# A change to a kernel

A Trainium2 kernel in raw Bass. Each change is traced through the code before it is run; then its result is given, and at the end why.

## The inputs

From the reference program:

~~~python
D_MODEL = 1024
BATCH = 1
SEQ = 1024
DEPTH = 1
HEAD_DIM = 64
Q_BLOCK = 128
EPS = 1e-6
A_HEADS = 8
A_W = A_HEADS * HEAD_DIM
B_HEADS = 8
B_W = B_HEADS * HEAD_DIM
B_Q_RANK = 256
B_KV_RANK = 128
IDX_HEADS = 8
IDX_DIM = 32
IDX_TOPK_MAX = 256
C_GROUPS = ((128, 1), (512, 4), (2048, 16))
C_HEADS_PER_GROUP = 4
C_HEADS = C_HEADS_PER_GROUP * len(C_GROUPS)
C_W = C_HEADS * HEAD_DIM
IN_WIDTHS = (A_W, A_W, A_W, A_HEADS, A_W,
             B_Q_RANK, B_KV_RANK, IDX_DIM, IDX_HEADS, B_W,
             C_W, C_W, C_W, C_W,
             D_MODEL, D_MODEL, D_MODEL)
D_IN = sum(IN_WIDTHS)
kernel_name = "hybrid_fox_dsa_dilated_gated"
F32 = jnp.float32
_drawn_inputs = setup_inputs
def setup_inputs(seed: int = 0) -> dict:
    key = jax.random.key(seed)
    ks = jax.random.split(key, 16)
    nrm = lambda k, shape, fan_in: jax.random.normal(k, shape, F32) * (fan_in ** -0.5)
    return {
        "x": jax.random.normal(ks[0], (BATCH, SEQ, D_MODEL), F32),
        "norm_g": 1.0 + 0.05 * jax.random.normal(ks[1], (DEPTH, D_MODEL), F32),
        "w_in": nrm(ks[2], (DEPTH, D_MODEL, D_IN), D_MODEL),
        "b_forget": 1.0 + 0.5 * jax.random.normal(ks[3], (DEPTH, A_HEADS), F32),
        "g_cq": 1.0 + 0.05 * jax.random.normal(ks[4], (DEPTH, B_Q_RANK), F32),
        "w_uq": nrm(ks[5], (DEPTH, B_Q_RANK, B_W), B_Q_RANK),
        "w_uq_idx": nrm(ks[6], (DEPTH, B_Q_RANK, IDX_HEADS * IDX_DIM), B_Q_RANK),
        "g_ckv": 1.0 + 0.05 * jax.random.normal(ks[7], (DEPTH, B_KV_RANK), F32),
        "w_ukv": nrm(ks[8], (DEPTH, B_KV_RANK, 2 * HEAD_DIM), B_KV_RANK),
        "w_a": nrm(ks[9], (DEPTH, A_W, D_MODEL), A_W),
        "w_b": nrm(ks[10], (DEPTH, B_W, D_MODEL), B_W),
        "w_c": nrm(ks[11], (DEPTH, C_W, D_MODEL), C_W),
        "w_o": nrm(ks[12], (DEPTH, D_MODEL, D_MODEL), D_MODEL),
        "final_g": 1.0 + 0.05 * jax.random.normal(ks[13], (D_MODEL,), F32),
    }
def setup_inputs(seed=0):
    import zlib
    import numpy as np
    out = dict(_drawn_inputs(seed))
    spreads = {}
    factors = {'g_ckv': 6.884}
    for name, (base, spread) in spreads.items():
        noise = np.random.default_rng([zlib.crc32(name.encode()), seed]).standard_normal(out[name].shape)
        drawn = base * np.exp(spread * noise) if base else spread * noise
        out[name] = __import__('jax').numpy.asarray(drawn.astype(out[name].dtype))
    for name, factor in factors.items():
        out[name] = (out[name] * factor).astype(out[name].dtype)
    return out
~~~

## The kernel

This version passes the check below. Parts that the changes do not touch are left out, as marked.

~~~python
from contextlib import ExitStack
import numpy as np
import concourse.bass as bass
from concourse import mybir
P = 128
D = 1024
T = 1024
KC = D // P
TB = T // P
HALF = 512
HD = 64
A_HEADS, B_HEADS, C_HEADS, IDX_HEADS = 8, 8, 12, 8
IDX_DIM = 32
TOPK = 256
ROUNDS = TOPK // 8
EPS = 1e-6
SCALE = HD ** -0.5
C_GROUPS = ((128, 1), (512, 4), (2048, 16))
NEG = -1e30
CAUSAL = -1e38
TAKEN = -3e38
SELECT_US = {"c": (0.9, 2.2), "c_merge": (2.0, 0.0), "a": (0.0, 3.2)}
WIDTHS = (("qa", 512), ("ka", 512), ("va", 512), ("fa", 8), ("za", 512), ("cq", 256), ("ckv", 128), ("kidx", 32),
          ("widx", 8), ("zb", 512), ("qc", 768), ("kc", 768), ("vc", 768), ("zc", 768), ("ga", D), ("gb", D), ("gc", D))
COL, at = {}, 0
for _n, _w in WIDTHS:
    COL[_n] = at
    at += _w
F32, F32R, BF16 = mybir.dt.float32, mybir.dt.float32r, mybir.dt.bfloat16
ALU = mybir.AluOpType
ACTF = mybir.ActivationFunctionType
RAW = 3
SPL = 3
PTS = {"a": 4, "b": 2, "c": 4}
LOW = 32
ROWS = LOW + C_HEADS
NCH = {"a": 4, "b": 4, "c": 6}
def c_slope(h):
    return float(np.float32(2.0 ** (-8.0 * (h + 1) / C_HEADS)))
def build_plan():
    plan, uses, blocks = [], [0] * 4, []
    count = {"ring": 0, "tp": 0, "hs": 0, "S": 0, "L": 0, "unit": 0, "z": 0, "bp": 0, "qk": 0}
    tiles, unit_of_tp, units_seen = {}, [], []
    def use(b):
        uses[b] += 1
        return b, uses[b] - 1
    def ring():
        count["ring"] += 1
        return use(2 + count["ring"] % 2)
    def nxt(name, n=1):
        count[name] += n
        return count[name] - n
    def step(kind, **kw):
        plan.append((kind, kw))
        return kw
    later, defer = [], [False]
    def flush_later():
        while later:
            later.pop(0)()
    def tile_pieces(kind, c, src, chunks=KC, **kw):
# ... lines 61 to 75 left out
        for base in range(0, chunks, 4):
# ... lines 77 to 87 left out
    def tile(*args, **kw):
        for _ in tile_pieces(*args, **kw):
            pass
    fill, owed = [], [0.0]
    def pump(pieces):
        owed[0] += pieces
        while owed[0] >= 1 and fill:
            owed[0] -= 1
            flush_later()
            try:
                next(fill[0])
            except StopIteration:
                fill.pop(0)
                owed[0] += 1
        if not fill:
            owed[0] = 0.0
    def flush():
        while fill:
            pump(1)
        flush_later()
    def softmax_run(units, before, rate):
        n = len(units)
        defer[0] = True
# ... lines 111 to 132 left out
                plan.append(("turn", x))
            flush_later()
        defer[0] = False
    def pair_run(units, before, rate):
        n = len(units)
        defer[0] = True
        for s in range(n + 1):
            for f in before.get(s, []):
                f()
            if s < n:
                x = units[s]
                x["slots"] = 2 if x["W"] > HALF else 1
                x.update(S=nxt("S", x["slots"]), L=nxt("L", 2), unit=nxt("unit"))
                units_seen.append(x)
                plan.append(("logits", x))
            if s:
                x = units[s - 1]
                parts = [(hh, c) for hh in range(2) for c in range(x["W"] // P)]
                x["groups"] = []
                for g0 in range(0, len(parts), 4):
                    x["groups"].append(dict(use=ring(), tp=nxt("tp"), parts=parts[g0:g0 + 4]))
                    unit_of_tp.append(x)
                plan.append(("turn", x))
            if s < n:
                plan.append(("exp", units[s]))
            pump(rate)
            flush_later()
            if s:
                x["pv"] = ring()
                plan.append(("pv", x))
            pump(rate)
            flush_later()
        defer[0] = False
    def attend(br, after):
        units, before = [], {}
        for ch in range(NCH[br]):
            def v_turns(ch=ch):
                flush()
                for half in range(2):
                    tiles["V" + br, ch, half] = ring()
                    step("v_turn", br=br, ch=ch, half=half, use=tiles["V" + br, ch, half])
                fill.extend(qkv(br, ch + 1) if ch + 1 < NCH[br] else after())
            at = len(units)
            before.setdefault(at, []).append(v_turns)
            if br == "a":
                def bcast(ch=ch):
                    for th in range(2):
                        for h in (2 * ch, 2 * ch + 1):
                            tiles["negc", h, th] = ring()
                            step("c_bcast", h=h, th=th, u=tiles["negc", h, th])
                before.setdefault(at, []).append(bcast)
            for b in range(TB):
                W = {0: P * min(b + 1, 2), 1: P * (b % 2 + 1), 2: P}[ch // 2] if br == "c" else P * (b + 1)
                units.append(dict(br=br, ch=ch, b=b, W=W))
        pair_run(units, before, 0.8)
        flush()
    def qkv(br, ch):
        return [tile_pieces(w + br, ch, "h") for w in "qkv"]
    def share_turns(br):
        for half in range(2):
            step("share_turn", br=br, half=half, use=ring(), hs=nxt("hs"))
# ... lines 194 to 225 left out
    def project(kind, c, th):
        step(kind, c=c, th=th, u=ring(), hs=nxt("hs"))
        low[kind, c] = count["hs"]
# ... lines 229 to 245 left out
        for half in range(2):
# ... lines 247 to 250 left out
    pump(1)
    share_turns("c")
    step("phase", name="c_merge")
    flush()
    step("phase", name="a")
    attend("a", lambda: [])
    step("phase", name="b")
    share_turns("a")
# ... lines 259 to 270 left out
    for half in range(2):
        for cc in range(KC):
# ... lines 273 to 275 left out
def hybrid_layer_kernel(nc, x, norm_g, w_in, b_forget, g_cq, w_uq, w_uq_idx, g_ckv, w_ukv, w_a, w_b, w_c, w_o, final_g,
                        out):
    plan, blocks, info = build_plan()
    tiles, units = info["tiles"], info["units"]
    with ExitStack() as ctx:
        def sb(name, shape, dt=F32, es=ctx):
            return es.enter_context(nc.sbuf_tensor(name, shape, dt))
        def psum(name, cols):
            return ctx.enter_context(nc.psum_tensor(name, [P, cols], F32))
        def sem(name):
            return ctx.enter_context(nc.semaphore(name))
# ... lines 287 to 305 left out
        top8 = sb("top8", [P, 8])
# ... lines 307 to 309 left out
        qs = sb("qs", [P, B_HEADS // 2])
        def at(kib, name, shape, dt=F32):
            with ExitStack() as es:
                if kib:
                    sb(name + "_below", [P, int(kib * 256)], F32, es)
                return sb(name, shape, dt, es)
# ... lines 316 to 328 left out
        Y = {"c": at(0, "yc", [P, 6, T]), "a": at(0, "ya", [P, 4, T]), "b": at(64, "yb", [P, 4, T])}
        Q = {"c": [at(k, f"qc{k}", [P, T]) for k in (24, 36)],
             "a": [at(k, f"qa{k}", [P, 2, T], F32R) for k in (80, 16)]}
        K = {"c": [at(k, f"kc{k}", [P, T]) for k in (28, 40)],
             "a": [at(k, f"ka{k}", [P, 2, T], F32R) for k in (88, 56)]}
        V = {"c": [at(k, f"vc{k}", [P, TB, P]) for k in (32, 44)], "a": [at(k, f"va{k}", [P, TB, P]) for k in (68, 24)],
             "b": at(96, "vb", [P, TB, HD], F32R)}
        VT = {"c": at(48, "vtc", [P, T]), "a": at(72, "vta", [P, T])}
        PR = {"c": at(52, "pc", [P, 2, 2 * P]), "a": at(28, "pa", [P, 2, T]), "b": at(32, "pb", [P, 2, T])}
        PT = {"c": at(54, "ptc", [P, 4, 4, P]), "a": at(36, "pta", [P, 4, 4, P]), "b": at(40, "ptb", [P, 2, 2, 4, P], F32R)}
        bmc = at(62, "bmc", [P, 2, 2 * P])
        negc, selA = at(44, "negc", [P, 2, T]), at(52, "selA", [ROWS, A_HEADS, P], F32R)
        khb, qb, srow = at(80, "khb", [P, 2, T], F32R), at(88, "qb", [P, 2, T], F32R), at(76, "srow", [P, T])
        statT, natS = at(24, "statT", [8, 3, T]), at(36, "natS", [P, TB, 3, 2, 4])
# ... lines 343 to 345 left out
        YH = {"c": at(0, "ych", [P, 6, T], F32R), "a": at(0, "yah", [P, 4, T], F32R), "b": at(64, "ybh", [P, 4, T], F32R)}
        YL = {"c": at(24, "ycl", [P, 6, T], F32R), "a": at(16, "yal", [P, 4, T], F32R), "b": at(0, "ybl", [P, 4, T], F32R)}
# ... lines 348 to 353 left out
        fg, junk_o = score[:, 0:D], score[:, D:2 * D]
        bank = [psum(f"bank{i}", HALF) for i in range(4)]
        slot = [psum(f"slot{i}", T) for i in range(2)]
        banks8 = [bank[0][:], bank[1][:], bank[2][:], bank[3][:], slot[0][:, 0:HALF], slot[0][:, HALF:T],
                  slot[1][:, 0:HALF], slot[1][:, HALF:T]]
        qb_dram = nc.dram_tensor("qb_scratch", [B_HEADS, P, T], F32R, kind="Internal").ap()
        kb_dram = nc.dram_tensor("kb_scratch", [P, 2, T], F32R, kind="Internal").ap()
        vb_dram = nc.dram_tensor("vb_scratch", [P, 2, TB, HD], F32R, kind="Internal").ap()
        m_dram = nc.dram_tensor("merged_scratch", [KC, P, T], F32, kind="Internal").ap()
# ... lines 363 to 369 left out
        bank_free = [sem(f"bank_free{i}") for i in range(4)]
        slot_full, slot_free, logit_ready = sem("slot_full"), sem("slot_free"), sem("logit_ready")
        high_ready, low_ready = sem("high_ready"), sem("low_ready")
        pool_consts, pool_causal, pool_srow = sem("pool_consts"), sem("pool_causal"), sem("pool_srow")
# ... lines 374 to 380 left out
        v_high, p_high = sem("v_high"), sem("p_high")
        kv_spilled, q_spilled = sem("kv_spilled"), sem("q_spilled")
        relu_used, score_done = sem("relu_used"), sem("score_done")
        bias_ready, sel_ready = sem("bias_ready"), sem("sel_ready")
        share_diff, share_exp, share_ready = sem("share_diff"), sem("share_exp"), sem("share_ready")
        z_tanh, z_mul, mixed = sem("z_tanh"), sem("z_mul"), sem("mixed")
        kv_in, qb_in = sem("kv_in"), [sem(f"qb_in{i}") for i in range(2)]
# ... lines 388 to 392 left out
        def full(eng, u):
            eng.wait_ge(bank_full[u[0]], u[1] + 1)
        def freed(eng, u):
            eng.wait_ge(bank_free[u[0]], u[1] + 1)
        def claim(pe, u):
            if u[1]:
                pe.wait_ge(bank_free[u[0]], u[1])
        def phase_end(eng, name, k):
            if name == "pool":
                eng.sem_inc(ended[name], 1)
            else:
                eng.drain().then_inc(ended[name], 1)
            if name != "pe":
                for other in ended:
                    if other != name:
                        eng.wait_ge(ended[other], k)
        def block_done(eng, n):
            if blocks[n]["last"]:
                full(eng, blocks[n]["done"])
            else:
                eng.wait_ge(w_used, sum(not b["last"] for b in blocks[:n + 1]))
        loads, arrived = [], [0] * RAW
        for n, b in enumerate(blocks):
            rows = slice(b.get("base", 0) * P, (b.get("base", 0) + b["nk"]) * P)
            kind, c = b["kind"], b["c"]
            def cols(w, col, width=P):
                return w[rows, col:col + width].rearrange("(k p) c -> p k c", p=P)
# ... lines 420 to 430 left out
        def v_tokens(br, ch, t, b):
            g = ch // 2 if br == "c" else 0
            if g == 1:
                return t.rearrange("q (x r) -> q r x", r=4)[:, b // 2, (b % 2) * P:(b % 2 + 1) * P]
            return t[:, b * P:(b + 1) * P]
        def score_of(i):
            o = P * i * (i + 1) // 2
            return score[:, o:o + P * (i + 1)]
        def heads(u):
            return (u["hh"],) if u["br"] == "b" else (0, 1)
        def logit_bias(u, hh):
            if u["br"] == "a":
                return negc[:, hh, 0:u["W"]]
            if u["br"] == "b":
                return score_of(u["b"])
            return bmc[:, hh, 0:P] if u["ch"] // 2 == 2 else bmc[:, hh, 2 * P - u["W"]:2 * P]
        def stats_of(u, hh):
            if u["br"] == "c":
                h4 = 2 * (u["ch"] % 2) + hh
                return stat[:, u["ch"] // 2, u["b"], 0, h4:h4 + 1], stat[:, u["ch"] // 2, u["b"], 1, h4:h4 + 1]
            k, h = logit_of(u, hh) % 8, 2 * u["ch"] + hh
            return nmax[:, k:k + 1], den[:, u["b"], h:h + 1]
        def logit_of(u, hh):
            return u["L"] if u["br"] == "b" else u["L"] + hh
        def slot_of(u, hh):
            if u["br"] == "b":
                return u["S"], slot[u["S"] % 2][:, 0:u["W"]]
            if u["slots"] == 2:
                return u["S"] + hh, slot[(u["S"] + hh) % 2][:, 0:u["W"]]
            return u["S"], slot[u["S"] % 2][:, hh * HALF:hh * HALF + u["W"]]
        def last_slot(u):
            return u["S"] + u.get("slots", 1) - 1
        steps = {}
        for kind, a in plan:
# ... lines 465 to 478 left out
        def turned_room(eng, grp):
            pts = PTS[info["unit_of_tp"][grp["tp"]]["br"]]
            if grp["tp"] >= pts:
                full(eng, info["unit_of_tp"][grp["tp"] - pts]["pv"])
# ... lines 483 to 509 left out
        def _(pool):
            g = nc.gpsimd
            chain = [0]
            def then(ins):
                chain[0] += 1
                ins.then_inc(pool_consts, 1)
                pool.wait_ge(pool_consts, chain[0])
# ... lines 517 to 538 left out
            def load_first_sums(branches):
                for c in range(2):
                    pool.wait_ge(m_stored[c], 16 * (KC // 2) * branches)
                    pool.dma_start(ms[:, c, :], m_dram[c]).then_inc(m_loaded[c], 16)
            k = 0
            for kind, a in plan:
                if kind == "phase":
                    k += 1
                    if a["name"] == "c":
                        pool.wait_ge(kv_spilled, 32)
                        pool.wait_ge(q_spilled, 32 * B_HEADS)
                        for i in range(2, TB):
                            pool.wait_ge(score_done, i - 1)
                            m = score_of(i)[:, P * i:P * (i + 1)]
                            g.affine_select(m, m, [[-1, P]], ALU.is_ge, CAUSAL, base=0,
                                            channel_multiplier=1).then_inc(pool_causal, 1)
                    if k > 1:
                        phase_end(pool, "pool", k - 1)
                    if a["name"] == "c":
                        g.iota(srow[:], [[1, T]], base=0, channel_multiplier=-1,
                               allow_small_or_imprecise_dtypes=True).then_inc(pool_srow, 1)
                    if a["name"] == "b":
                        pool.dma_start(khb[:], kb_dram).then_inc(kv_in, 16)
# ... lines 562 to 570 left out
                elif kind == "rms_sum" and a["name"] == "cq":
                    pool.wait_ge(pw_high, 1)
                    g.tensor_tensor(uq_hl[:, 1], uq_raw[:], uq_hl[:, 0].bitcast(F32), ALU.subtract).then_inc(pw_low, 1)
                    g.tensor_tensor(ix_hl[:, 1], ix_raw[:], ix_hl[:, 0].bitcast(F32), ALU.subtract).then_inc(pw_low, 1)
                    for r, s in ((0, 0), (1, 0), (2, 1)):
                        ins = g.tensor_tensor(ukv_hl[:, 1, r, :], ukv_raw[:, s, :], ukv_hl[:, 0, r, :].bitcast(F32),
# ... lines 577 to 619 left out
        def _(pe):
            def split_product(out_, wh, wl, mh, ml, start, stop):
                pe.matmul(out_, wh, mh, start=start, stop=False)
                pe.matmul(out_, wh, ml, start=False, stop=False)
                return pe.matmul(out_, wl, mh, start=False, stop=stop)
            k = 0
            for kind, a in plan:
# ... lines 627 to 702 left out
                elif kind == "i_dots":
# ... lines 704 to 708 left out
                    W = (a["i"] + 1) * P
# ... lines 710 to 851 left out
                    pe.matmul(bank[u[0]][:], s[:, 2 * a["c"]:2 * a["c"] + 2, :].rearrange("p h d -> p (h d)"),
                              shares[z][:, th * HALF:(th + 1) * HALF], start=True, stop=True).then_inc(bank_full[u[0]], 1)
                elif kind == "final":
                    for b in range(4):
                        pe.wait_ge(bank_free[b], a["uses"][b])
                    pe.wait_ge(slot_free, a["S"])
                    for half in range(2):
                        if half == 0:
# ... lines 860 to 862 left out
                        for cc, tb in order:
                            if half == 0 and tb == 0:
                                pe.wait_ge(m_low, cc + 1)
                                pe.wait_ge(w_low, a["first"] + cc + 1)
                            if half == 1 and cc == 0:
                                pe.wait_ge(o_free, tb + 1)
                                if tb == 0:
                                    pe.wait_ge(w_low, a["first"] + 2 * KC)
# ... lines 871 to 877 left out
        def _(act):
            A = nc.scalar.activation
            chain = [0]
            done = [0]
            def then(ins):
                chain[0] += 1
                ins.then_inc(act_chain, 1)
                act.wait_ge(act_chain, chain[0])
# ... lines 886 to 896 left out
                            block_done(act, n - SPL)
                        dst, src = w_hl[:, n % SPL, 0, 0:b["nk"], :], w_raw[:, n % RAW, 0:b["nk"], :]
                    A(dst, src, ACTF.Copy).then_inc(w_high, 1)
            k = 0
            for kind, a in plan:
                if kind == "phase":
                    k += 1
# ... lines 904 to 915 left out
                elif kind == "x_turn":
                    full(act, a["use"])
                    A(hs[:, 0, a["kc"], a["th"] * HALF:(a["th"] + 1) * HALF], bank[a["use"][0]][:], ACTF.Copy,
                      scale=gn[:, a["kc"]:a["kc"] + 1]).then_inc(high_ready, 1)
                elif kind == "block":
                    if a["th"] == 0:
                        split_high(min(a["n"] + SPL, info["first_wo"]))
                elif kind in ("cq", "ckv", "small"):
                    th = a["th"]
                    full(act, a["u"][th])
                    dst = small[:] if kind == "small" else c_raw[a["c"]][:]
                    A(dst[:, th * HALF:(th + 1) * HALF], bank[th][:], ACTF.Copy).then_inc(bank_free[th], 1)
                elif kind == "rms_sum":
                    for c in range(a["n"]):
# ... lines 930 to 993 left out
                elif kind == "i_dots":
# ... lines 995 to 997 left out
                    W = (a["i"] + 1) * P
# ... lines 999 to 1058 left out
                elif kind == "turn":
                    for grp in a["groups"]:
# ... lines 1061 to 1067 left out
                        else:
                            A(PT[a["br"]][:, grp["tp"] % 4, 0:n, :].rearrange("p c q -> p (c q)"), bank[b][:, 0:n * P],
                              ACTF.Copy).then_inc(bank_free[b], 1)
                elif kind == "pv":
                    br, ch, b = a["br"], a["ch"], a["b"]
# ... lines 1073 to 1080 left out
                    else:
                        y = v_tokens(br, ch, y, b)
                    A(y, src, ACTF.Copy).then_inc(bank_free[a["pv"][0]], 1)
                elif kind == "stat_turn":
                    full(act, a["use"])
                    g, half = a["g"], a["half"]
                    y, src = statT[:, g, :], bank[a["use"][0]][0:8, :]
# ... lines 1088 to 1092 left out
                    else:
                        y = y.rearrange("q (u c) -> q c u", c=16)[:, 8 * half:8 * half + 8, :]
                        src = src.rearrange("q (c u) -> q c u", c=8)
                    A(y, src, ACTF.Copy).then_inc(bank_free[a["use"][0]], 1)
                elif kind == "stat_back":
                    full(act, a["use"])
                    A(natS[:].rearrange("p i g a h -> p (i g a h)"), bank[a["use"][0]][:, 0:TB * 24],
                      ACTF.Copy).then_inc(bank_free[a["use"][0]], 1)
                    act.wait_ge(share_diff, 1)
                    A(eS[:], eS[:], ACTF.Exp).then_inc(share_exp, 1)
# ... lines 1103 to 1108 left out
                elif kind == "z":
                    br, c, th = a["br"], a["c"], a["th"]
                    full(act, a["u"][th])
                    if c:
                        act.wait_ge(low_ready, split_of[br, c - 1, th] + 1)
                    A(tm[:, 2 * th, :], bank[th][:], ACTF.Tanh, scale=0.5).then_inc(z_tanh, 1)
                elif kind == "z_split":
                    th = a["th"]
# ... lines 1117 to 1134 left out
                elif kind == "final":
                    for cc in range(KC):
                        if cc >= KC - 2:
                            A(hs[:, 0, cc, :], mT[:, cc, :], ACTF.Copy, scale=0.25).then_inc(m_high, 1)
                        split_high(a["first"] + cc + 1)
                    act.wait_ge(m_low, KC)
                    split_high(a["first"] + 2 * KC)
                    for b in range(TB):
                        act.wait_ge(res_ready, b + 1)
                        A(junk_o, xo[b], ACTF.Square, accum_out=ssq[:, b:b + 1]).then_inc(o_ssq, 1)
                        act.wait_ge(o_var, b + 1)
                        A(rstd[:, 1, b:b + 1], rstd[:, 0, b:b + 1], ACTF.Sqrt).then_inc(o_root, 1)
        @block.vector
        def _(dve):
# ... lines 1149 to 1151 left out
            def then(ins):
                chain[0] += 1
                ins.then_inc(dve_chain, 1)
                dve.wait_ge(dve_chain, chain[0])
            def split_low(upto):
                while done[0] < min(upto, len(blocks)):
                    n = done[0]
                    b = blocks[n]
                    done[0] += 1
                    dve.wait_ge(w_high, n + 1)
                    if b["kind"] == "wo":
                        hi, lo = wo_hl[b["half"]][:, 0, b["c"], :], wo_hl[b["half"]][:, 1, b["c"], :]
                        src = w_raw[:, n % RAW].rearrange("p k c -> p (k c)")
                    else:
                        hi, lo = w_hl[:, n % SPL, 0, 0:b["nk"], :], w_hl[:, n % SPL, 1, 0:b["nk"], :]
                        src = w_raw[:, n % RAW, 0:b["nk"], :]
                    v.tensor_tensor(lo, src, hi.bitcast(F32), ALU.subtract).then_inc(w_low, 1)
            rounds = [(i, r) for i in range(2, TB) for r in range(ROUNDS)]
            credit, at_round = [0.0], [0]
            def select(us):
                credit[0] += us
                while at_round[0] < len(rounds):
                    i, r = rounds[at_round[0]]
                    cost = 2 * P * (i + 1) / 960 + 0.2
                    if credit[0] < cost:
                        return
                    credit[0] -= cost
                    at_round[0] += 1
                    if r == 0:
                        dve.wait_ge(pool_causal, i - 1)
                    then(v.max(top8[:], score_of(i)))
                    then(v.match_replace(score_of(i), top8[:], score_of(i), TAKEN))
                    if r == ROUNDS - 1:
                        then(v.tensor_scalar(score_of(i), score_of(i), 0.66 * TAKEN, NEG, ALU.is_ge, ALU.mult))
                        dve.wait_ge(pool_srow, 1)
                        then(v.scalar_tensor_tensor(score_of(i), score_of(i), float(-P * i), srow[:, 0:P * (i + 1)],
                                                    ALU.add, ALU.add))
            def low_of(dst, src, hi):
                v.tensor_tensor(dst, src, hi.bitcast(F32), ALU.subtract).then_inc(low_ready, 1)
            def zero_rows(rows):
                v.tensor_scalar(rows[:].rearrange("p (i t) -> p i t", t=P), ident[0:ROWS, :].unsqueeze(1).to_broadcast(
                    [ROWS, TB, P]), 0.0, None, ALU.mult).then_inc(rows_zero, 1)
            def spread(to, heads):
                d = to.shape[2]
                then(v.tensor_copy(to[:], ident[0:ROWS, 0:heads].unsqueeze(2).to_broadcast([ROWS, heads, d])))
                v.tensor_copy(to[LOW:LOW + heads], ident[LOW:LOW + heads, LOW:LOW + heads].unsqueeze(2).to_broadcast(
                    [heads, heads, d])).then_inc(sel_ready, 1)
            def m_split_low(cc):
                dve.wait_ge(m_high, cc + 1)
                v.scalar_tensor_tensor(hs[:, 1, cc, :], mT[:, cc, :], 0.25, hs[:, 0, cc, :].bitcast(F32), ALU.mult,
                                       ALU.subtract).then_inc(m_low, 1)
            rate = (0.0, 0.0)
            k = 0
            for kind, a in plan:
                if kind == "phase":
                    k += 1
                    if a["name"] == "b":
                        select(1e9)
                    if k > 1:
                        phase_end(dve, "dve", k - 1)
                    if a["name"] == "x":
# ... lines 1213 to 1216 left out
                        for th in range(2):
                            hb = slice(4 * th, 4 * th + 4)
                            dve.wait_ge(ssq_ready, th + 1)
                            v.tensor_scalar(rstd[:, 0, hb], ssq[:, hb], 1.0 / D, EPS, ALU.mult, ALU.add).then_inc(var_ready, 1)
                            dve.wait_ge(root_ready, th + 1)
                            then(v.reciprocal(rstd[:, 2, hb], rstd[:, 1, hb]))
                            for i in range(4 * th, 4 * th + 4):
                                v.tensor_scalar(xn[:, i, :], xn[:, i, :], rstd[:, 2, i:i + 1], None,
                                                ALU.mult).then_inc(x_scaled, 1)
                        dve.wait_ge(consts_in, 64)
                    rate = SELECT_US.get(a["name"], (0.0, 0.0))
                    if a["name"] == "a":
                        spread(selA, A_HEADS)
                    if a["name"] == "c_stats":
# ... lines 1231 to 1234 left out
                elif kind == "x_turn":
# ... lines 1236 to 1238 left out
                    v.scalar_tensor_tensor(hs[:, 1, a["kc"], ts], bank[b][:], gn[:, a["kc"]:a["kc"] + 1],
                                           hs[:, 0, a["kc"], ts].bitcast(F32), ALU.mult,
                                           ALU.subtract).then_inc(bank_free[b], 1)
                    if a["hs"] == 2 * KC - 1:
                        for x_turn in steps["x_turn"]:
                            freed(dve, x_turn["use"])
                        dve.sem_inc(low_ready, 2 * KC)
                elif kind == "block":
                    if a["th"] == 0:
                        split_low(min(a["n"] + SPL, info["first_wo"]))
                    select(rate[0])
                elif kind == "rms_sum":
                    width = P * a["n"]
                    for th, u in enumerate(a["u"]):
                        full(dve, u)
                        v.tensor_scalar(c_tmp[:, 0, th * HALF:(th + 1) * HALF], bank[u[0]][:], 1.0 / width, EPS, ALU.mult,
                                        ALU.add).then_inc(rms_var, 1)
                    n0 = 2 * (a["name"] == "ckv")
                    dve.wait_ge(rms_root, n0 + 2)
# ... lines 1258 to 1261 left out
                elif kind == "rms_norm":
                    for c in range(a["n"]):
                        ch = a["first_chunk"] + c
                        v.scalar_tensor_tensor(c_raw[ch][:], c_raw[ch][:], gq[:, ch:ch + 1], c_tmp[:, 0, :], ALU.mult,
                                               ALU.mult).then_inc(rms_y, 1)
                    dve.wait_ge(rms_y, a["first_chunk"] + a["n"])
                    for c in range(a["n"]):
# ... lines 1269 to 1274 left out
                elif kind == "forget":
# ... lines 1276 to 1278 left out
                    v.tensor_tensor_scan(c_raw[0][0:A_HEADS, :], mn, c_tmp[0:A_HEADS, 0, :], 0.0, ALU.add,
                                         ALU.subtract).then_inc(cum_ready, 1)
                    dve.wait_ge(cum_high, 1)
                    v.tensor_tensor(rowsT[LOW:LOW + A_HEADS, :], c_raw[0][0:A_HEADS, :], rowsT[0:A_HEADS, :].bitcast(F32),
                                    ALU.subtract).then_inc(cum_low, 1)
                    dve.wait_ge(kidx_high, 1)
                    v.tensor_tensor(kidx_hl[64:128, :], small[64:128, :], kidx_hl[64:128, :].bitcast(F32),
# ... lines 1286 to 1322 left out
                elif kind == "i_dots":
# ... lines 1324 to 1326 left out
                    if a["h"] == 0:
                        v.tensor_scalar(score_of(i), relu_t[:, a["n"] % 2, 0:W], w, None, ALU.mult).then_inc(relu_used, 1)
                    else:
                        dve.wait_ge(relu_used, a["n"] - 5)
                        v.scalar_tensor_tensor(score_of(i), relu_t[:, a["n"] % 2, 0:W], w, score_of(i), ALU.mult,
                                               ALU.add).then_inc(relu_used, 1)
                    if a["h"] == IDX_HEADS - 1:
                        dve.wait_ge(relu_used, a["n"] + 1)
# ... lines 1335 to 1346 left out
                elif kind == "turn":
                    for grp in a["groups"] if a["br"] == "b" else []:
                        b, n = grp["use"][0], grp["nc"]
                        if a["br"] == "b":
                            dve.wait_ge(p_high, grp["bp"] + 1)
                            hi, lo = (PT["b"][:, grp["tp"] % 2, part, 0:n, :].rearrange("p c q -> p (c q)") for part in range(2))
                            v.tensor_tensor(lo, bank[b][:, 0:n * P], hi.bitcast(F32), ALU.subtract).then_inc(bank_free[b], 1)
                    select(rate[1])
                elif kind == "stat_back":
                    freed(dve, a["use"])
                    nm = [natS[:, :, g, 0, :] for g in range(3)]
# ... lines 1358 to 1382 left out
                elif kind == "z":
# ... lines 1384 to 1386 left out
                    dve.wait_ge(z_tanh, a["zn"] + 1)
                    v.scalar_tensor_tensor(z, z, 1.0, bank[th][:], ALU.add, ALU.mult).then_inc(bank_free[th], 1)
                    freed(dve, a["u"][th])
                    sh = a["share"]
# ... lines 1391 to 1438 left out
_INS = ["x", "norm_g", "w_in", "b_forget", "g_cq", "w_uq", "w_uq_idx", "g_ckv", "w_ukv", "w_a", "w_b", "w_c", "w_o",
        "final_g"]
_OUTS = [((1, T, D), "float32")]
def kernel(**inputs):
# ... lines 1443 to 1448 left out
    for name in _INS:
        a = _np.ascontiguousarray(inputs[name])
        arrays[f"in_{name}_dram"] = a
        args.append(nc.dram_tensor(f"in_{name}_dram", a.shape, _mybir.dt.from_np(a.dtype), kind="ExternalInput").ap())
    for i, (shape, dtype) in enumerate(_OUTS):
        dt = _mybir.dt.from_np(_np.dtype(dtype))
        args.append(nc.dram_tensor(f"out_{i}_dram", shape, dt, kind="ExternalOutput").ap())
# ... lines 1456 to 1459 left out
~~~

## The check

Each version is built for the chip and then run in the instruction-level simulator with its race detector on. The run must end, and the outputs must be finite and agree with the reference within bounds. A version can fail by a data race, a semaphore race, a deadlock, NaN or inf, wrong values, a read of memory that it has not written, or a refusal by the build. The simulator fills memory that was never written with NaN and refuses most reads of bytes that still belong to an earlier tile. The race detector takes semaphore waits and drains, with what follows from them, as order. Queue order serves between TensorE's matmuls and transposes, except in the row-tile case below; on another engine it does not order a compute instruction's write after an earlier compute instruction's read, whatever the distance. It also counts as data races, when nothing orders them, two engines on one PSUM bank and 32-partition quadrant, reads included; two matmuls from different row tiles of one tiling mode into one bank and quadrant; and two Pool instructions in which different Q7 cores both read or both write the same 16 partitions, the cores being counted from each operand's start partition. A wait on an engine's compute instruction covers its earlier compute instructions. Most reads of SBUF or PSUM bytes last written under another tensor's name are refused, padding included.

## Change 1, to the kernel above

~~~diff
--- before.py
+++ after.py
@@ -12,14 +12,13 @@
 A_HEADS, B_HEADS, C_HEADS, IDX_HEADS = 8, 8, 12, 8
 IDX_DIM = 32
 TOPK = 256
-ROUNDS = TOPK // 8
+PICKS = 6
+BY_ACT = (4, 5)
 EPS = 1e-6
 SCALE = HD ** -0.5
 C_GROUPS = ((128, 1), (512, 4), (2048, 16))
 NEG = -1e30
 CAUSAL = -1e38
-TAKEN = -3e38
-SELECT_US = {"c": (0.9, 2.2), "c_merge": (2.0, 0.0), "a": (0.0, 3.2)}
 WIDTHS = (("qa", 512), ("ka", 512), ("va", 512), ("fa", 8), ("za", 512), ("cq", 256), ("ckv", 128), ("kidx", 32),
           ("widx", 8), ("zb", 512), ("qc", 768), ("kc", 768), ("vc", 768), ("zc", 768), ("ga", D), ("gb", D), ("gc", D))
 COL, at = {}, 0
@@ -27,13 +26,14 @@
     COL[_n] = at
     at += _w
 F32, F32R, BF16 = mybir.dt.float32, mybir.dt.float32r, mybir.dt.bfloat16
+F16, I32, U8 = mybir.dt.float16, mybir.dt.int32, mybir.dt.uint8
 ALU = mybir.AluOpType
 ACTF = mybir.ActivationFunctionType
 RAW = 3
 SPL = 3
 PTS = {"a": 4, "b": 2, "c": 4}
 LOW = 32
-ROWS = LOW + C_HEADS
+ROWS = P
 NCH = {"a": 4, "b": 4, "c": 6}
 def c_slope(h):
     return float(np.float32(2.0 ** (-8.0 * (h + 1) / C_HEADS)))
@@ -133,6 +133,12 @@
                 plan.append(("turn", x))
             flush_later()
         defer[0] = False
+    picking = [("bit", n) for n in range(32)] + [("bound", 0), ("count", 0)]
+    picking += [(kind, i) for i in range(2, TB) for kind in ("ties", "mask")]
+    def pick():
+        if picking:
+            kind, n = picking.pop(0)
+            step(kind, n=n)
     def pair_run(units, before, rate):
         n = len(units)
         defer[0] = True
@@ -155,6 +161,8 @@
                 plan.append(("turn", x))
             if s < n:
                 plan.append(("exp", units[s]))
+                if units[s]["br"] == "c" and s % 3 == 2:
+                    pick()
             pump(rate)
             flush_later()
             if s:
@@ -251,7 +259,15 @@
     pump(1)
     share_turns("c")
     step("phase", name="c_merge")
+    pieces = 0
+    while fill:
+        pump(1)
+        pieces += 1
+        if pieces % 2 == 0:
+            pick()
     flush()
+    while picking:
+        pick()
     step("phase", name="a")
     attend("a", lambda: [])
     step("phase", name="b")
@@ -336,6 +352,10 @@
         VT = {"c": at(48, "vtc", [P, T]), "a": at(72, "vta", [P, T])}
         PR = {"c": at(52, "pc", [P, 2, 2 * P]), "a": at(28, "pa", [P, 2, T]), "b": at(32, "pb", [P, 2, T])}
         PT = {"c": at(54, "ptc", [P, 4, 4, P]), "a": at(36, "pta", [P, 4, 4, P]), "b": at(40, "ptb", [P, 2, 2, 4, P], F32R)}
+        idle_out, ties = at(96, "idle_out", [P, T], BF16), at(96, "ties", [P, T], F16)
+        idle_out8, state = at(71, "idle_out8", [P, 6 * P], U8), at(71.75, "state", [P, 10, PICKS], I32)
+        bits, cand, keep, pos, val, thr, over, above, carry, need = (state[:, i, :] for i in range(10))
+        pos, val, thr, over, need = (t.bitcast(F32) for t in (pos, val, thr, over, need))
         bmc = at(62, "bmc", [P, 2, 2 * P])
         negc, selA = at(44, "negc", [P, 2, T]), at(52, "selA", [ROWS, A_HEADS, P], F32R)
         khb, qb, srow = at(80, "khb", [P, 2, T], F32R), at(88, "qb", [P, 2, T], F32R), at(76, "srow", [P, T])
@@ -354,8 +374,8 @@
         fg, junk_o = score[:, 0:D], score[:, D:2 * D]
         bank = [psum(f"bank{i}", HALF) for i in range(4)]
         slot = [psum(f"slot{i}", T) for i in range(2)]
-        banks8 = [bank[0][:], bank[1][:], bank[2][:], bank[3][:], slot[0][:, 0:HALF], slot[0][:, HALF:T],
-                  slot[1][:, 0:HALF], slot[1][:, HALF:T]]
+        banks8 = [slot[0][:, 0:HALF], slot[0][:, HALF:T], slot[1][:, 0:HALF], slot[1][:, HALF:T],
+                  bank[2][:], bank[3][:], bank[0][:], bank[1][:]]
         qb_dram = nc.dram_tensor("qb_scratch", [B_HEADS, P, T], F32R, kind="Internal").ap()
         kb_dram = nc.dram_tensor("kb_scratch", [P, 2, T], F32R, kind="Internal").ap()
         vb_dram = nc.dram_tensor("vb_scratch", [P, 2, TB, HD], F32R, kind="Internal").ap()
@@ -381,6 +401,7 @@
         v_high, p_high = sem("v_high"), sem("p_high")
         kv_spilled, q_spilled = sem("kv_spilled"), sem("q_spilled")
         relu_used, score_done = sem("relu_used"), sem("score_done")
+        cand_ready, act_counted, dve_counted = sem("cand_ready"), sem("act_counted"), sem("dve_counted")
         bias_ready, sel_ready = sem("bias_ready"), sem("sel_ready")
         share_diff, share_exp, share_ready = sem("share_diff"), sem("share_exp"), sem("share_ready")
         z_tanh, z_mul, mixed = sem("z_tanh"), sem("z_mul"), sem("mixed")
@@ -555,7 +576,7 @@
                     if k > 1:
                         phase_end(pool, "pool", k - 1)
                     if a["name"] == "c":
-                        g.iota(srow[:], [[1, T]], base=0, channel_multiplier=-1,
+                        g.iota(srow[:], [[1, T]], base=P - T, channel_multiplier=-1,
                                allow_small_or_imprecise_dtypes=True).then_inc(pool_srow, 1)
                     if a["name"] == "b":
                         pool.dma_start(khb[:], kb_dram).then_inc(kv_in, 16)
@@ -852,8 +873,6 @@
                     pe.matmul(bank[u[0]][:], s[:, 2 * a["c"]:2 * a["c"] + 2, :].rearrange("p h d -> p (h d)"),
                               shares[z][:, th * HALF:(th + 1) * HALF], start=True, stop=True).then_inc(bank_full[u[0]], 1)
                 elif kind == "final":
-                    for b in range(4):
-                        pe.wait_ge(bank_free[b], a["uses"][b])
                     pe.wait_ge(slot_free, a["S"])
                     for half in range(2):
                         if half == 0:
@@ -864,6 +883,9 @@
                             if half == 0 and tb == 0:
                                 pe.wait_ge(m_low, cc + 1)
                                 pe.wait_ge(w_low, a["first"] + cc + 1)
+                            if half == 0 and cc == 0 and tb >= 4:
+                                b = (2, 3, 0, 1)[tb - 4]
+                                pe.wait_ge(bank_free[b], a["uses"][b])
                             if half == 1 and cc == 0:
                                 pe.wait_ge(o_free, tb + 1)
                                 if tb == 0:
@@ -1081,6 +1103,13 @@
                     else:
                         y = v_tokens(br, ch, y, b)
                     A(y, src, ACTF.Copy).then_inc(bank_free[a["pv"][0]], 1)
+                elif kind == "bit":
+                    act.wait_ge(cand_ready, a["n"] + 1)
+                    for j in BY_ACT:
+                        W = P * (j + 3)
+                        ins = A(idle_out[:, 0:W], score_of(j + 2), ACTF.Sign, bias=cand[:, j:j + 1].bitcast(F32), scale=-1.0,
+                                accum_out=val[:, j:j + 1])
+                    ins.then_inc(act_counted, 1)
                 elif kind == "stat_turn":
                     full(act, a["use"])
                     g, half = a["g"], a["half"]
@@ -1166,26 +1195,30 @@
                         hi, lo = w_hl[:, n % SPL, 0, 0:b["nk"], :], w_hl[:, n % SPL, 1, 0:b["nk"], :]
                         src = w_raw[:, n % RAW, 0:b["nk"], :]
                     v.tensor_tensor(lo, src, hi.bitcast(F32), ALU.subtract).then_inc(w_low, 1)
-            rounds = [(i, r) for i in range(2, TB) for r in range(ROUNDS)]
-            credit, at_round = [0.0], [0]
-            def select(us):
-                credit[0] += us
-                while at_round[0] < len(rounds):
-                    i, r = rounds[at_round[0]]
-                    cost = 2 * P * (i + 1) / 960 + 0.2
-                    if credit[0] < cost:
-                        return
-                    credit[0] -= cost
-                    at_round[0] += 1
-                    if r == 0:
-                        dve.wait_ge(pool_causal, i - 1)
-                    then(v.max(top8[:], score_of(i)))
-                    then(v.match_replace(score_of(i), top8[:], score_of(i), TAKEN))
-                    if r == ROUNDS - 1:
-                        then(v.tensor_scalar(score_of(i), score_of(i), 0.66 * TAKEN, NEG, ALU.is_ge, ALU.mult))
-                        dve.wait_ge(pool_srow, 1)
-                        then(v.scalar_tensor_tensor(score_of(i), score_of(i), float(-P * i), srow[:, 0:P * (i + 1)],
-                                                    ALU.add, ALU.add))
+            def next_bit(n):
+                if n == 0:
+                    dve.wait_ge(pool_causal, PICKS)
+                    for j in range(PICKS):
+                        W = P * (j + 3)
+                        v.memset(thr[:, j:j + 1], float(W - 2 * TOPK + 1 if j in BY_ACT else W - TOPK))
+                    v.memset(cand, 0).then_inc(cand_ready, 1)
+                    return
+                dve.wait_ge(act_counted, n)
+                dve.wait_ge(dve_counted, n)
+                then(v.tensor_tensor(over, val, thr, ALU.subtract))
+                if n == 1:
+                    then(v.tensor_scalar(pos, over, 0.5, None, ALU.is_lt))
+                    then(v.tensor_scalar(keep, over, 0.5, None, ALU.is_ge))
+                    then(v.tensor_scalar(bits, keep, 31, None, ALU.logical_shift_left))
+                else:
+                    then(v.scalar_tensor_tensor(keep, over, 0.5, pos, ALU.is_lt, ALU.is_equal))
+                    then(v.copy_predicated(bits, keep, cand))
+                if n < 32:
+                    v.tensor_scalar(cand, bits, 1 << (31 - n), None, ALU.bitwise_or).then_inc(cand_ready, 1)
+            def count(j, op):
+                W = P * (j + 3)
+                return v.tensor_scalar(idle_out8[:, 0:W] if W <= 6 * P else idle_out[:, 0:W], score_of(j + 2),
+                                       cand[:, j:j + 1].bitcast(F32), None, op, ALU.add, accum_out=val[:, j:j + 1])
             def low_of(dst, src, hi):
                 v.tensor_tensor(dst, src, hi.bitcast(F32), ALU.subtract).then_inc(low_ready, 1)
             def zero_rows(rows):
@@ -1200,13 +1233,10 @@
                 dve.wait_ge(m_high, cc + 1)
                 v.scalar_tensor_tensor(hs[:, 1, cc, :], mT[:, cc, :], 0.25, hs[:, 0, cc, :].bitcast(F32), ALU.mult,
                                        ALU.subtract).then_inc(m_low, 1)
-            rate = (0.0, 0.0)
             k = 0
             for kind, a in plan:
                 if kind == "phase":
                     k += 1
-                    if a["name"] == "b":
-                        select(1e9)
                     if k > 1:
                         phase_end(dve, "dve", k - 1)
                     if a["name"] == "x":
@@ -1224,7 +1254,6 @@
                                 v.tensor_scalar(xn[:, i, :], xn[:, i, :], rstd[:, 2, i:i + 1], None,
                                                 ALU.mult).then_inc(x_scaled, 1)
                         dve.wait_ge(consts_in, 64)
-                    rate = SELECT_US.get(a["name"], (0.0, 0.0))
                     if a["name"] == "a":
                         spread(selA, A_HEADS)
                     if a["name"] == "c_stats":
@@ -1246,7 +1275,6 @@
                 elif kind == "block":
                     if a["th"] == 0:
                         split_low(min(a["n"] + SPL, info["first_wo"]))
-                    select(rate[0])
                 elif kind == "rms_sum":
                     width = P * a["n"]
                     for th, u in enumerate(a["u"]):
@@ -1351,7 +1379,54 @@
                             dve.wait_ge(p_high, grp["bp"] + 1)
                             hi, lo = (PT["b"][:, grp["tp"] % 2, part, 0:n, :].rearrange("p c q -> p (c q)") for part in range(2))
                             v.tensor_tensor(lo, bank[b][:, 0:n * P], hi.bitcast(F32), ALU.subtract).then_inc(bank_free[b], 1)
-                    select(rate[1])
+                elif kind == "bit":
+                    next_bit(a["n"])
+                    dve.wait_ge(cand_ready, a["n"] + 1)
+                    for j in range(PICKS):
+                        if j not in BY_ACT:
+                            ins = count(j, ALU.is_lt)
+                    ins.then_inc(dve_counted, 1)
+                elif kind == "bound":
+                    next_bit(32)
+                    then(v.tensor_scalar(above, bits, 0xFFFF, None, ALU.bitwise_and))
+                    then(v.tensor_scalar(above, above, 1.0, None, ALU.add))
+                    then(v.tensor_scalar(carry, above, 16, None, ALU.logical_shift_right))
+                    then(v.tensor_scalar(keep, bits, 16, None, ALU.logical_shift_right))
+                    then(v.tensor_tensor(carry, carry, keep, ALU.add))
+                    then(v.tensor_scalar(above, above, 0xFFFF, None, ALU.bitwise_and))
+                    then(v.scalar_tensor_tensor(above, carry, 16, above, ALU.logical_shift_left, ALU.bitwise_or))
+                    then(v.tensor_scalar(keep, bits, 31, None, ALU.logical_shift_right))
+                    v.tensor_copy(cand, bits)
+                    then(v.tensor_copy(carry, above))
+                    v.copy_predicated(cand, keep, above)
+                    then(v.copy_predicated(carry, keep, bits))
+                    for j in range(PICKS):
+                        ins = count(j, ALU.is_gt)
+                    then(ins)
+                elif kind == "count":
+                    own = slice(BY_ACT[0], BY_ACT[-1] + 1)
+                    then(v.tensor_scalar(keep[:, own], val[:, own], TOPK - 0.5, None, ALU.is_gt))
+                    then(v.copy_predicated(cand[:, own], keep[:, own], carry[:, own]))
+                    then(v.tensor_scalar(above, cand, 0x7F800000, None, ALU.bitwise_and))
+                    then(v.scalar_tensor_tensor(cand.bitcast(F32), above.bitcast(F32), 0.0, cand.bitcast(F32), ALU.is_gt,
+                                                ALU.mult))
+                    for j in range(PICKS):
+                        ins = count(j, ALU.is_gt)
+                    then(ins)
+                    then(v.tensor_scalar(need, val, -1.0, float(TOPK), ALU.mult, ALU.add))
+                elif kind == "ties":
+                    i, j, W = a["n"], a["n"] - 2, P * (a["n"] + 1)
+                    edge, t = cand[:, j:j + 1].bitcast(F32), ties[:, 0:W]
+                    then(v.tensor_scalar(t, score_of(i), edge, None, ALU.is_equal))
+                    then(v.tensor_tensor_scan(t, t, t, 0.0, ALU.add, ALU.max))
+                    then(v.tensor_scalar(t, t, need[:, j:j + 1], None, ALU.is_gt))
+                elif kind == "mask":
+                    i, j, W = a["n"], a["n"] - 2, P * (a["n"] + 1)
+                    edge, t = cand[:, j:j + 1].bitcast(F32), ties[:, 0:W]
+                    then(v.scalar_tensor_tensor(t, score_of(i), edge, t, ALU.is_equal, ALU.mult))
+                    then(v.scalar_tensor_tensor(score_of(i), score_of(i), edge, t, ALU.is_lt, ALU.add))
+                    dve.wait_ge(pool_srow, 1)
+                    then(v.scalar_tensor_tensor(score_of(i), score_of(i), NEG, srow[:, T - W:T], ALU.mult, ALU.add))
                 elif kind == "stat_back":
                     freed(dve, a["use"])
                     nm = [natS[:, :, g, 0, :] for g in range(3)]
~~~

### Trace

1. Hunks in order.
- Constants: `ROUNDS`, `TAKEN`, `SELECT_US` go; `PICKS = 6`, `BY_ACT = (4, 5)`, F16/I32/U8 arrive; `ROWS` goes from 44 to 128 (`selA`, `zero_rows`, `spread`).
- Plan: `picking` holds 32 "bit", "bound", "count" and 12 "ties"/"mask" steps, issued in `pair_run` for c, in "c_merge", and drained before phase "a".
- SBUF: `idle_out` (BF16) and `ties` (F16) at 96 KiB, `idle_out8` at 71, `state` at 71.75, cut into ten [128, 6] views.
- `banks8` reordered: slots first, then banks 2, 3, 0, 1.
- Semaphores `cand_ready`, `act_counted`, `dve_counted`.
- `srow` iota base becomes `P - T`.
- PE "final": the `bank_free` waits move into the loop.
- ScalarE "bit": Sign with accumulator into `val[:, 4:6]`.
- VectorE: `select` replaced by `next_bit`, `count` and the five new step kinds.

2. Plan counts. `picking` has 32 + 2 + 12 = 46 entries. Branch c has 6 × 8 = 48 units; `s % 3 == 2` gives s = 2, 5, …, 47, so 16 picks, bits 0 to 15. The remaining 30 come in "c_merge". All end before `phase_end` of phase "a".

3. Placement in bytes. `idle_out` and `ties`: 2048 B from 96 KiB. `idle_out8`: 768 B, 71 to 71.75 KiB. `state`: `int(71.75 * 256)` = 18368 words = 73472 B, 240 B long, ending at 73712, below 72 KiB (73728). Among printed tiles, `vb` (96), `va68` (68 to 72), `yb` and `ybh` (both 64 to 80) overlap these, and belong to phases "a", "b" and "b_merge", after the barrier. `srow` at 76 is clear. `selA` grows in partitions only, 8 × 128 × 4 = 4 KiB per partition as before. The allocations in lines 316 to 328, 343 to 345 and 348 to 353 are left out.

4. Semaphore counts. `cand_ready`: n = 0 gives 1 through the memset, n = 1..31 one each, total 32; both engines wait n + 1, at most 32. `act_counted` and `dve_counted` rise by one per bit; `next_bit(n)` waits n, and `next_bit(32)` waits 32, reached by bit 31. `pool_causal` reaches 6 over i = 2..7, equal to `PICKS`. Could one increment run ahead and meet an earlier wait? Increment n + 2 of `cand_ready` follows `dve.wait_ge(act_counted, n + 1)`, which follows ScalarE's wait for n + 1, so each wait is met by one increment. Both engines walk the same plan and wait only on the same or an earlier step: no cycle.

5. Order inside the bit loop. n = 0: the `thr` memsets precede the `cand` memset on VectorE, so the wait on `cand_ready` ≥ 1 covers them. `val` columns 0..3 come from `count`, 4..5 from ScalarE, different bytes; the read `over = val - thr` follows both counted waits. Does the rewrite of `cand` overtake its readers? At n = 2, counts of bit 1 read `cand`; `act_counted`, `dve_counted` ≥ 2 cover them, and `copy_predicated(bits, keep, cand)` is under `then` before `cand` is written. The next writes of `val` follow `cand_ready`, raised after the chained read of `val`. `pos`, `keep`, `bits` are first written at n = 1 and first read afterwards.

6. Scratch outputs. Four VectorE counts (W = 384, 512, 640, 768, all ≤ 768) write `idle_out8` back to back; two ScalarE instructions (W = 896, 1024) write `idle_out` back to back. These are writes after writes on one queue, and the Trainium skill, "PSUM — Partial Sum Buffer", gives these queues as strict FIFO; the check names only write after read as unserved by queue order. In "bound", VectorE writes `idle_out` for j = 4, 5 after `act_counted` ≥ 32. `ties` is written under its own name by the `is_equal` before the scan reads it, after `then(ins)` of "count".

7. "bound", line by line. The first eight operations are chained by `then`. Then:
- `v.tensor_copy(cand, bits)`, no wait;
- `then(v.tensor_copy(carry, above))`, whose wait covers both copies;
- `v.copy_predicated(cand, keep, above)` reads `keep`, `above`, writes `cand`;
- `then(v.copy_predicated(carry, keep, bits))` reads `keep`, `bits`, writes `carry`, no overlap with its neighbour's write, and its wait covers both.
The write of `cand` after the reads of bit 31 is covered by the counted waits at 32. No unordered pair is left here.

8. Operand legality. All `state` views start at partition 0, so no two-input instruction mixes quadrants. Shifts, AND and OR run on I32 in and out. The add `above + 1.0` runs in fp32 on values ≤ 65536, exact below 2^24; `carry + keep` stays ≤ 65536 too and is exact either way. Accumulators go to `val`, an F32 view, as the Trainium skill, "DVE: scalar operands, raw-bit mode, write accounting and state across instructions", requires instead of int32. The scan writes F16 counts up to 1024, integers exact to 2048. Whether the builder accepts an F16 scan output, a U8 main output with an accumulator, or an integer immediate in `scalar_tensor_tensor` with a shift, the Trainium skill does not say; these stay open risks of refusal.

9. Search arithmetic. VectorE columns: `val` = count below `cand`, `thr` = W − 256, so `over < 0.5` means at least 256 entries ≥ `cand`. ScalarE columns: `val` = #below − #above, `thr` = W − 511; without ties 2L − W − (W − 511) ≤ 0 gives L ≤ W − 256, the same test. For i = 2, row 0 has 257 causal keys, so the threshold is a real score. Positive case: a bit is kept while ≥ 256 remain at or above, giving the 256th value. Negative case: kept while fewer than 256 are at or above, ending one pattern short, which `bits + 1` in `above` repairs through `keep = bits >> 31`. Could `cand` be Inf or NaN? Bit 30 gives 2.0; all exponent bits set needs `bits` to reach 0x7F000000 or 0xFF000000 (1.7e38), which the test refuses in both signs. A zero or denormal edge is flushed to 0 in "count". With ScalarE, equality gives Sign 0, so the edge may be one pattern off; `count(is_gt)` ≥ 256 then swaps in `carry`, the neighbour above.

10. Ties and mask. The scan computes max(t + state, t), a running count; entries beyond `need` = 256 − #above are marked, ANDed with equality, added to `score < edge`, and scaled by `NEG`. Causal −1e38 entries fall below the edge. `srow[p, t] = t − p + 128 − 1024`; at t = 1024 − W + k it equals k − p + 128 − W = k − p − 128·i, as before (i = 7: t = k, k − p − 896). `pool_srow` is waited before the read of `srow`.

11. PE "final". `banks8[0..3]` are slot halves, covered by `slot_free`; tb = 4..7 map to banks 2, 3, 0, 1, matching `(2, 3, 0, 1)[tb - 4]`, waited at cc = 0, half 0. `order` and the readers of `banks8` are left out. With `ROWS` = 128, `zero_rows` and `spread` write all 128 rows from `ident`; the extra contraction rows meet zero rows.

12. Weighing. No printed line shows a certain fault. Open possibilities, in order of being met: a builder refusal of the narrow outputs in step 8, an overlap with unprinted tiles at 71 or 96 KiB, and the scratch rewrites of step 6. The riskiest new access is the rewrite of `cand` while ScalarE reads it as bias, closed by `dve.wait_ge(act_counted, n)`. The version is expected to pass.

Verdict before the run: it passes the check (chance of passing: 60 in 100).

### Result

The version failed with a data race.

~~~text
RaceCondition: Single-core race (core 0)
WRITE(idle_out8) without proper synchronization with prior op WRITE(idle_out8) which is DVE instruction #154, but this WRITE is only synchronized with DVE instructions through #153.
Prior Instruction I-14072 : DVE TensorScalarPtr wait:S[cand_ready]>=1 out=[dt.uint8@idle_out8_set:[[768, 128], [1, 384]], dt.float32@state_set+24:[[60, 128], [1, 1]]] in=[dt.float32@score_set+384:[[4608, 128], [1, 384]], dt.float32@state_set+6:[[60, 128], [1, 1]]] op0=AluOpType.is_lt reverse0=False op1=AluOpType.add reverse1=False apply_transpose=False is_tensor_scalar_addr=False is_scalar_tensor_tensor=False is_tensor_tensor_scan=False negate_second_output=False 
Current Instruction I-14073 : DVE TensorScalarPtr out=[dt.uint8@idle_out8_set:[[768, 128], [1, 512]], dt.float32@state_set+25:[[60, 128], [1, 1]]] in=[dt.float32@score_set+768:[[4608, 128], [1, 512]], dt.float32@state_set+7:[[60, 128], [1, 1]]] op0=AluOpType.is_lt reverse0=False op1=AluOpType.add reverse1=False apply_transpose=False is_tensor_scalar_addr=False is_scalar_tensor_tensor=False is_tensor_tensor_scan=False negate_second_output=False 
~~~

## Trying a fix

At bit 0, VectorE count I-14072 (j = 0, DVE #154) writes 384 bytes of `idle_out8`. I-14073 (j = 1) writes 512 bytes from the same start, but is ordered only after DVE instructions through #153. `count` gives every narrow column one scratch start, and the added loop `ins = count(j, ALU.is_lt)` puts no wait between writes. Step 6 excused this by queue order, which does not serve two VectorE writes here. The `is_gt` loops in "bound" and "count" repeat it on `idle_out8` and, for j = 4, 5, `idle_out`; ScalarE's two Signs overlap in `idle_out`. A repair can be a completion wait between neighbours. The existing `then` supplies it without more SBUF; the last instruction of each bit keeps its counted increment.

~~~diff
--- before.py
+++ after.py
@@ -1110,4 +1110,6 @@
                         ins = A(idle_out[:, 0:W], score_of(j + 2), ACTF.Sign, bias=cand[:, j:j + 1].bitcast(F32), scale=-1.0,
                                 accum_out=val[:, j:j + 1])
+                        if j != BY_ACT[-1]:
+                            then(ins)
                     ins.then_inc(act_counted, 1)
                 elif kind == "stat_turn":
@@ -1386,4 +1388,6 @@
                         if j not in BY_ACT:
                             ins = count(j, ALU.is_lt)
+                            if j + 1 < BY_ACT[0]:
+                                then(ins)
                     ins.then_inc(dve_counted, 1)
                 elif kind == "bound":
@@ -1402,6 +1406,5 @@
                     then(v.copy_predicated(carry, keep, bits))
                     for j in range(PICKS):
-                        ins = count(j, ALU.is_gt)
-                    then(ins)
+                        then(count(j, ALU.is_gt))
                 elif kind == "count":
                     own = slice(BY_ACT[0], BY_ACT[-1] + 1)
@@ -1412,6 +1415,5 @@
                                                 ALU.mult))
                     for j in range(PICKS):
-                        ins = count(j, ALU.is_gt)
-                    then(ins)
+                        then(count(j, ALU.is_gt))
                     then(v.tensor_scalar(need, val, -1.0, float(TOPK), ALU.mult, ALU.add))
                 elif kind == "ties":
~~~

Every scratch write now follows a wait on its predecessor. Between bits, the `dve_counted` wait orders VectorE, and `act_counted` then `cand_ready` order ScalarE. `act_counted` and `dve_counted` still rise once per bit, so their thresholds stand; the chains wait only on their own engine's preceding instruction, so no cycle arises. The patch uses no more memory. The remaining risk lies in faults the early stop hid: unprinted tiles at the new addresses, and the ties and mask arithmetic. Chance of passing: 80 in 100.

The patched version passed the check.

The run confirms that the patched version passes the check, and that the race hid no other fault that the check reports. It was not run on a chip. The patch removes the race with real waits. The "bound", "count" and ScalarE hunks were not tested alone, so the run does not prove each of them necessary.

## Why change 1 failed

The rule that decides the case is in the check: queue order serves "between TensorE's matmuls and transposes, except in the row-tile case below". Two VectorE or two ScalarE writes to the same bytes need a semaphore wait or a drain between them, and the message applies this to two writes that nothing reads. Before the change, `select` passed each of its VectorE instructions through `then`, so the rewrites of `top8` and of the scores were ordered.

By the code, only the checker objects: no printed line reads `idle_out8` or `idle_out`, and the accumulators go to separate columns of `val`, so which write lands last changes no result. The added waits give the order that the check asks for and leave the computed values as they were.

The trace in hindsight. Step 6 found the pair, "Four VectorE counts", and closed it on "strict FIFO; the check names only write after read as unserved by queue order". Two things were assumed. The Trainium skill, "PSUM — Partial Sum Buffer", gives FIFO for the queue and states completion in program order for matmuls. The check grants queue order only "between TensorE's matmuls and transposes, except in the row-tile case below"; its mention of write after read did not exempt write after write.

The earlier kernel showed the practice: its repeated scratch write `A(junk_o, xo[b], ACTF.Square, accum_out=ssq[:, b:b + 1])` increments `o_ssq` and is followed by `act.wait_ge(o_var, b + 1)` before the next trip. That is likely the order that protected it, though the VectorE lines that raise `o_var` are left out.

Step 7 ended on "No unordered pair is left here" but passed over the last loop of "bound", where `ins = count(j, ALU.is_gt)` writes `idle_out8` for j = 0..3 and `idle_out` for j = 4, 5 with no wait between. Step 12's "No printed line shows a certain fault" was false, since the loop over `count` is printed and breaks the rule. It named the scratch rewrites last among its open possibilities, though the pair occurs already at bit 0. The refusal risks of step 8 and the overlaps feared in step 12 did not arise, since the patched version passed. The counts of steps 2 to 4 hold.

To carry over. When a change makes two instructions of an engine other than TensorE write the same bytes, check that a semaphore wait or a drain orders the second after the first. This race detector does not take queue order for it, even if the bytes are a scratch output that is never read, as with instructions wanted only for `accum_out`.
